# A change to a kernel

A Trainium2 kernel in raw Bass. Each change is traced through the code before it is run; then its result is given, and at the end why.

## The inputs

From the reference program:

~~~python
D_MODEL = 1024
BATCH = 1
SEQ = 256
DEPTH = 2
N_MIXERS = 2
N_META = 16
GDN_HEADS = 8
GDN_HEAD_DIM = 128
GDN_WIDTH = GDN_HEADS * GDN_HEAD_DIM
GDN_CONV = 4
CHUNK = 64
META_PAD = (-N_META) % CHUNK
SC_WIDTH = D_MODEL
SC_CONV = 3
D_FF = 2816
FFN_CONV = 3
N_LAYERS_A = (DEPTH + 1) // 2
N_LAYERS_B = DEPTH // 2
ALPHA = (2.0 * DEPTH) ** 0.25
BETA_INIT = (8.0 * DEPTH) ** -0.25
LN_EPS = 1e-5
RMS_EPS = 1e-6
L2_EPS = 1e-6
DEPTH_2 = 1
FOURIER_GROUPS = 4
FOURIER_WIDTH = D_MODEL // 2
FOURIER_GROUP_DIM = FOURIER_WIDTH // FOURIER_GROUPS
MLA_HEADS = 8
QK_NOPE_DIM = 64
QK_ROPE_DIM = 32
V_HEAD_DIM = (D_MODEL // 2) // MLA_HEADS
Q_LORA_RANK = 384
KV_LORA_RANK = 256
Q_BLOCK = 128
ROPE_THETA = 10000.0
NORM_EPS = 1e-6
N_ADA = 9
W_IN_COLS = FOURIER_WIDTH + Q_LORA_RANK + KV_LORA_RANK + QK_ROPE_DIM + 2 * D_MODEL
SPLIT_1 = FOURIER_WIDTH
SPLIT_2 = SPLIT_1 + Q_LORA_RANK
SPLIT_3 = SPLIT_2 + KV_LORA_RANK
SPLIT_4 = SPLIT_3 + QK_ROPE_DIM
_drawn_inputs = setup_inputs
def setup_inputs(seed=0):
    out = dict(first_inputs(seed))
    for name, value in second_inputs(seed + 1).items():
        if name != "x":
            out[name + "_2"] = value
    return out
def setup_inputs(seed=0):
    import zlib
    import numpy as np
    out = dict(_drawn_inputs(seed))
    spreads = {}
    factors = {'a_norm': 8.0,
     'ada_b_2': 4.644,
     'ffn1_norm_2': 8.0,
     'mix_norm_2': 8.0,
     'q_norm_2': 8.0,
     'w_q_up_2': 8.0,
     'kv_norm_2': 8.0,
     'w_kv_up_2': 4.573,
     'w_mla_out_2': 4.599,
     'ffn2_norm_2': 64.0,
     'final_norm_2': 8.847}
    for name, (base, spread) in spreads.items():
        noise = np.random.default_rng([zlib.crc32(name.encode()), seed]).standard_normal(out[name].shape)
        drawn = base * np.exp(spread * noise) if base else spread * noise
        out[name] = __import__('jax').numpy.asarray(drawn.astype(out[name].dtype))
    for name, factor in factors.items():
        out[name] = (out[name] * factor).astype(out[name].dtype)
    return out
~~~

## The kernel

This version passes the check below. Parts that the changes do not touch are left out, as marked.

~~~python
from contextlib import ExitStack
import numpy as np
import concourse.bass as bass
from concourse import mybir
F32 = mybir.dt.float32
F32R = mybir.dt.float32r
I32 = mybir.dt.int32
ALU = mybir.AluOpType
ACT = mybir.ActivationFunctionType
AX = mybir.AxisListType
P = 128
D = 1024
# ... lines 13 to 16 left out
META = 16
TOK = SEQ + META
D_FF = 2816
FT = D_FF // P
HEADS = 8
NBLK = 2 * HEADS + 1
MB = NBLK - 1
GROUPS = [(0, 4), (4, 4), (8, 4), (12, 4), (16, 1)]
ALPHA = (2.0 * 2) ** 0.25
LN_EPS, RMS_EPS, L2_EPS, NORM_EPS = 1e-5, 1e-6, 1e-6, 1e-6
# ... lines 27 to 60 left out
N_A = 262
# ... lines 62 to 64 left out
SLOTS = 4
SLOT_BLOCKS = FT // 2
U_V, U_Z = 2 * KT, 3 * KT
# ... lines 68 to 84 left out
BLOCKS_AFTER = {p.name: q.blocks for p, q in zip(PHASES, PHASES[1:])}
# ... lines 86 to 98 left out
RAW_TILES = {"a_out": 3, "down0": 2, "b_out": 3, "down1": 2}
# ... lines 100 to 116 left out
V_ANORM = _place(1)
V_ALOG = _place(NBLK)
V_DT = _place(NBLK)
# ... lines 120 to 127 left out
def build(nc, io):
    ctx = ExitStack()
    with ctx:
        sem = lambda name: ctx.enter_context(nc.semaphore(name))
# ... lines 132 to 165 left out
        small = new("small", [P, 512])
# ... lines 167 to 171 left out
        kvqm = new("kvqm", [P, 24 * META])
        zs = new("zs", [P, HEADS, N_A])
        gt = new("gt", [P, NBLK, P])
        bn = new("bn", [P, NBLK, P])
        ex_at = spot[0]
        ex = new("ex", [P, NBLK, P])
        ca = new("ca", [P, NBLK, P])
        gu = new("gu", [P, NBLK, P])
        st = new("st", [P, HEADS, P])
        assert spot[0] <= ring_at
        sqs = at("sqs", [P, 2 * NBLK, P], F32, ex_at)
        ktm = at("ktm", [P, NBLK, P], F32, xb_at)
        ot = gt
# ... lines 185 to 221 left out
        ps = [ctx.enter_context(nc.psum_tensor(f"ps{i}", [P, 512], F32)) for i in range(8)]
        raw_loaded = [sem(f"raw_loaded{s}") for s in range(SLOTS)]
        hi_split = sem("hi_split")
        lo_split = sem("lo_split")
        unit_done = sem("unit_done")
        tiles_read = sem("tiles_read")
        ld_x, ld_small, ld_pos, ld_cm, ld_ada = [sem(f"ld_x{j}") for j in range(KT // 2)], sem("ld_small"), sem("ld_pos"), sem("ld_cm"), [sem("ld_ada0"), sem("ld_ada1")]
        ld_c = sem("ld_c")
        ada_done = sem("ada_done")
        rhs_hi, rhs_ready = sem("rhs_hi"), sem("rhs_ready")
        a_tap, a_conv, a_act = sem("a_tap"), sem("a_conv"), sem("a_act")
        f_tap, f_conv, f_gate, hid_hi, hid_ready = sem("f_tap"), sem("f_conv"), sem("f_gate"), sem("hid_hi"), sem("hid_ready")
        mean_mm, xc_ready, sq_ready, var_mm, y_ready, hf_ready = (sem(n) for n in ("mean_mm", "xc_ready", "sq_ready", "var_mm", "y_ready", "hf_ready"))
        sum_ready, guess_ready, eps_ready = sem("sum_ready"), sem("guess_ready"), sem("eps_ready")
        dve_step, act_step = sem("dve_step"), sem("act_step")
        out_done = sem("out_done")
        sums = sb[:, 1, :]
        v_ready, sq_sum, rest_col, rest_row, rstd_col, rstd_row = (sem(n) for n in ("v_ready", "sq_sum", "rest_col", "rest_row", "rstd_col", "rstd_row"))
        ident = cm[:, C_IDENT, :]
        ones = cm[:, C_ONES, :]
# ... lines 242 to 248 stand in the diff
        mm_rows, rows_read, sq_dve = sem("mm_rows"), sem("rows_read"), sem("sq_dve")
        mm_v0, v0_read, vm_ready, mm_s0, mm_o0, s_ready = (sem(n) for n in ("mm_v0", "v0_read", "vm_ready", "mm_s0", "mm_o0", "s_ready"))
        mm_ks, r_ready, mm_vn, vn_ready, mm_ds, mm_o, o_read, og_ready = (sem(n) for n in ("mm_ks", "r_ready", "mm_vn", "vn_ready", "mm_ds", "mm_o", "o_read", "og_ready"))
        mods_ready, ls_sq, lat_mm, lat_y, lat_hi, lat_ready = (sem(n) for n in ("mods_ready", "ls_sq", "lat_mm", "lat_y", "lat_hi", "lat_ready"))
        four1, pf_ready, four2, f_hi, f_ready = (sem(n) for n in ("four1", "pf_ready", "four2", "f_hi", "f_ready"))
        q_mm, q_read, k_mm, k_read, v_mm, v_read = (sem(n) for n in ("q_mm", "q_read", "k_mm", "k_read", "v_mm", "v_read"))
        rope_ready, s_mm, m_ready2, p_exp, p_ready, t_mm, t_read, o_mm, o_hi, o_ready, gates_ready, lat_v, lat_guess, late_g, late_u = (sem(n) for n in ("rope_ready", "s_mm", "m_ready2", "p_exp", "p_ready", "t_mm", "t_read", "o_mm", "o_hi", "o_ready", "gates_ready", "lat_v", "lat_guess", "late_g", "late_u"))
        ld_dft, ang_ready, cs_ready, y_hi, y_lo = (sem(n) for n in ("ld_dft", "ang_ready", "cs_ready", "y_hi", "y_lo"))
        warm_ready = sem("warm_ready")
        c_ready, b_tap, lo_added = sem("c_ready"), sem("b_tap"), sem("lo_added")
        ogb = at("ogb", [P, HEADS, N_A], F32, arena)
        def wide(x):
            return x[:].rearrange("p a n -> p (a n)")[:, 0:2 * SEQ]
        def col(i):
            return vec[:, bass.ds(i, 1)]
# ... lines 264 to 273 left out
        def eps_of(eps):
            c = 316 + (eps == RMS_EPS)
            return small[:, c:c + 1]
        def ln_shift(i):
            return lambda m: col(V_LN + (2 * i + 1) * KT + m)
        def ln_gain(i):
            return lambda m: col(V_LN + 2 * i * KT + m)
# ... lines 281 to 286 left out
        def blocks_at(kind, b0, n):
            at_ = kind * MB * P + b0 * P
            return kvq[:, at_:at_ + n * P] if b0 < MB else kvqm[:, kind * P:(kind + 1) * P]
# ... lines 290 to 295 left out
        rk, rq = small[:, 360:360 + NBLK], small[:, 360 + NBLK:360 + 2 * NBLK]
# ... lines 297 to 300 left out
        def halves_at(bank, n, part=slice(0, P)):
            return bank[part, 0:n * HALF].rearrange("p (b t) -> p b t", t=HALF)
        def S_(i):
            return small[:, i * NBLK:(i + 1) * NBLK]
# ... lines 305 to 311 left out
        def split_lo(dve, t, s, blocks):
# ... lines 313 to 315 left out
            nc.vector.tensor_tensor(wlo[:, s, 0:blocks * P], raw[:, s, 0:blocks * P],
                                    whi[:, s, 0:blocks * P], ALU.subtract).then_inc(lo_split, 1)
        def steps(eng, phase, body, done=0):
            t0, n = phase.first // SLOTS, phase.units // SLOTS
            after = BLOCKS_AFTER.get(phase.name, 0)
            whole = n if after == phase.blocks else n - 1
            with eng.Fori(done, whole) as i:
                body(i + t0, i, phase.blocks)
            if whole < n:
                body(n - 1 + t0, n - 1, after)
        def bcast(row, n):
            return row.unsqueeze(1).to_broadcast([row.shape[0], n, row.shape[-1]])
        class Steps:
# ... lines 329 to 334 left out
            def after(self, n=None):
                self.eng.wait_ge(self.s, self.n if n is None else n)
# ... lines 337 to 365 left out
        def _(pool):
            for g, i in OPENS_AT.items():
                b0, n = GROUPS[g]
                pool.wait_ge(kq_read, i + 1)
                nc.gpsimd.tensor_tensor(ca[:, b0:b0 + n, :], ca[:, b0:b0 + n, :], ex[:, b0:b0 + n, :], ALU.mult).then_inc(ca_ready, 1)
                pool.wait_ge(d_exp, 2 * i + 2)
# ... lines 372 to 376 left out
            for g in range(TOP_GROUPS):
                b0, n = GROUPS[g]
# ... lines 379 to 393 left out
        def _(act):
            mine = Steps(act, act_step)
# ... lines 396 to 398 left out
            mine(nc.scalar.activation(small[:, 312:313], eps_of(LN_EPS), ACT.Silu))
# ... lines 400 to 406 left out
            def a_silu(u, p):
                act.wait_ge(tiles_read, u + (SLOTS + 1))
                nc.scalar.activation(kvq[:, bass.ds(u * 256, 256)], tb[:, p, META:TOK], ACT.Silu)
                nc.scalar.activation(kvqm[:, bass.ds(u * META, META)], tb[:, p, 0:META], ACT.Silu).then_inc(a_act, 1)
            sqs_flat = sqs[:].rearrange("p b t -> p (b t)")
            def a_square(u):
                nc.scalar.activation(sqs_flat[:, bass.ds(u * 256, 256)], kvq[:, bass.ds(u * 256, 256)], ACT.Square).then_inc(sq_gdn, 1)
            def a_kvq(i, before=True):
                for s in range(SLOTS):
# ... lines 416 to 419 left out
                    nc.scalar.activation(tb[:, s % 2, :], ps[s][:, 0:TOK], ACT.Copy,
                                         scale=col(u * 4 + (V_ACONV + 3))).then_inc(a_tap, 1)
# ... lines 422 to 428 left out
            nc.scalar.activation(S_(4), S_(3), ACT.Exp, scale=-1.0).then_inc(g_act, 1)
            nc.scalar.activation(S_(5), S_(1), ACT.Exp, scale=-1.0).then_inc(g_act, 1)
            nc.scalar.activation(S_(6), vec[:, V_ALOG:V_ALOG + NBLK], ACT.Exp).then_inc(g_act, 1)
            act.wait_ge(g_act, 1)
            nc.scalar.activation(S_(4), S_(4), ACT.Ln, bias=1.0).then_inc(g_act, 1)
            a_kvq(1)
            act.wait_ge(g_dve, 2)
            nc.scalar.activation(S_(9), S_(7), ACT.Exp).then_inc(g_act, 1)
            nc.scalar.activation(S_(10), S_(10), ACT.Exp).then_inc(g_act, 1)
            nc.scalar.activation(S_(11), S_(8), ACT.Exp).then_inc(g_act, 1)
# ... lines 439 to 444 left out
            nc.scalar.activation(sqs_flat[:, 2 * MB * P:2 * NBLK * P], kvqm[:, 0:2 * P], ACT.Square).then_inc(sq_gdn, 1)
            def a_v(u):
                s = u % SLOTS
                act.wait_ge(unit_done, u + 1)
                nc.scalar.activation(tb[:, s % 2, :], ps[s][:, 0:TOK], ACT.Copy, scale=col(u * 4 + (V_ACONV + 3))).then_inc(a_tap, 1)
            def a_next_hi(u):
                split_hi(act, u // SLOTS + 1, u % SLOTS, KT)
            for u in range(U_V, U_Z - 2):
# ... lines 453 to 455 left out
            a_v(U_Z - 2)
            mine(nc.scalar.activation(small[:, 312:313], S_(7)[:, 0:1], ACT.Exp))
            def turned(g):
                b0, n = GROUPS[g]
# ... lines 460 to 462 left out
            def copy_x(m):
                (l, g), j = m, MERGE_AT[m]
                b0, n = GROUPS[g]
# ... lines 466 to 470 left out
            def unfold(g):
                b0, n = GROUPS[g]
                act.wait_ge(gu_ready, MERGE_AT[TOP - 1, g] + 1)
                nc.scalar.activation(gu[HIGH, b0:b0 + n, HIGH], gu[HIGH, b0:b0 + n, LOW], ACT.Copy).then_inc(unfolded, 1)
            def gate_exps(g):
                b0, n = GROUPS[g]
                act.wait_ge(d_diff, OPENS_AT[g] + 1)
                nc.scalar.activation(ex[:, b0:b0 + n, :], ex[:, b0:b0 + n, :], ACT.Exp).then_inc(d_exp, 1)
                nc.scalar.activation(gt[:, b0:b0 + n, :], ps[4][:, 0:n * P].rearrange("p (b t) -> p b t", t=P), ACT.Exp).then_inc(d_exp, 1)
            def gate_second(g):
                b0, n = GROUPS[g]
# ... lines 482 to 485 left out
            def turned_rows(f):
                kind, g = ROWS[f]
                b0, n = GROUPS[g]
                act.wait_ge(mm_tr, f + 1)
                for j in range(n):
                    b = b0 + j
                    last = nc.scalar.activation(blocks_at(2, b, 1) if kind else ktm[:, b, :], ps[6][:, j * P:(j + 1) * P], ACT.Copy,
                                                scale=S_(2 if kind else 15)[:, b:b + 1])
                last.then_inc(tr_read, 1)
            def early_z(u):
                act.wait_ge(unit_done, u + 1)
                nc.scalar.activation(zs[:, u - U_Z, :], ps[u % SLOTS][:, 0:N_A], ACT.Copy).then_inc(tiles_read, 1)
                a_next_hi(u)
            def early_silu():
                act.wait_ge(tiles_read, SLOTS + U_Z + EARLY_Z)
                nc.scalar.activation(zs[:, 0:EARLY_Z, :], zs[:, 0:EARLY_Z, :], ACT.Silu)
# ... lines 502 to 508 left out
            def meta_out():
                act.wait_ge(mm_o0, 1)
                nc.scalar.activation(ot[:, MB, :], ps[6][:, 0:P], ACT.Copy).then_inc(o_read, 1)
            for j in range(len(STEPS)):
# ... lines 513 to 518 left out
                if STEPS[j][0] == 0:
                    gate_exps(STEPS[j][1])
                    gate_second(STEPS[j][1])
                    if j < 2:
                        a_next_hi(U_Z - 2 + j)
                    if j == 0:
                        act.wait_ge(a_act, U_Z - 2)
                        a_v(U_Z - 1)
                    if 0 < j <= EARLY_Z:
                        early_z(U_Z + j - 1)
                if j == SILU_TABLE:
                    mine(nc.scalar.activation(small[:, 312:313], S_(7)[:, 0:1], ACT.Silu))
                if j == SILU_V0:
                    act.wait_ge(tiles_read, SLOTS + U_Z + EARLY_Z)
                    a_silu(U_Z - 2, 0)
                if j == SILU_V1:
                    a_silu(U_Z - 1, 1)
# ... lines 536 to 545 left out
            def a_z(u):
                s = u % SLOTS
                act.wait_ge(unit_done, u + 1)
                nc.scalar.activation(zs[:, u - U_Z, :], ps[s][:, 0:N_A], ACT.Silu).then_inc(tiles_read, 1)
                split_hi(act, u // SLOTS + 1, s, KT)
            for c in range(2):
                a_z(U_Z + 2 * c + EARLY_Z)
                for q in range(2):
                    act.wait_ge(mm_vn, 2 * c + q + 1)
                    nc.scalar.activation(vn[:, 4 * q:4 * q + 4, :], ps[6 + q][:, :], ACT.Copy).then_inc(vn_ready, 1)
                a_z(U_Z + 2 * c + EARLY_Z + 1)
                if c:
                    act.wait_ge(o_read, 3)
                    nc.scalar.activation(ex[:, MB, :], ot[:, MB, :], ACT.Square)
                    nc.scalar.activation(ex[:, 0:MB:2, :], ot[:, 0:MB:2, :], ACT.Square).then_inc(sq_gdn, 1)
                for q in range(2):
                    act.wait_ge(mm_o, 2 * c + q + 1)
                    nc.scalar.activation(ot[:, 8 * q + c:8 * q + 8:2, :],
# ... lines 564 to 569 stand in the diff
                nc.scalar.activation(hhi[:, h, 0:N_A], ogb[:, h, :], ACT.Copy).then_inc(rhs_hi, 1)
            def act_hidden(name, n, taps=None):
                def body(t, i, blocks):
                    for p in range(2):
                        s0, s1 = 2 * p, 2 * p + 1
                        j = i * 2 + p
                        act.wait_ge(unit_done, t * SLOTS + (s0 + 1))
                        if taps is not None:
                            c = j + CONV_AT[name]
                            nc.scalar.activation(tb[:, p, 0:n], ps[s0][:, 0:n], ACT.Copy, scale=col(j * 3 + taps)).then_inc(f_tap, 1)
                            split_hi(act, t + 1, s0, blocks)
                            act.wait_ge(f_conv, c * 2 + 2)
                            nc.scalar.activation(sb[:, p, 0:n], tb[:, p, 0:n], ACT.Silu).then_inc(f_gate, 1)
                        else:
                            nc.scalar.activation(sb[:, p, 0:n], ps[s0][:, 0:n], ACT.Silu).then_inc(f_gate, 1)
                            split_hi(act, t + 1, s0, blocks)
# ... lines 586 to 589 left out
            def act_before_ln(i, name, n):
                phase = PH[name]
                per = 2 if phase.blocks == SLOT_BLOCKS else 1
                t0, k, after = phase.first // SLOTS, phase.units // SLOTS, BLOCKS_AFTER[name]
                if name != "a_out":
                    mine(nc.scalar.activation(small[:, 314:315], eps_of(LN_EPS), ACT.Abs_reciprocal_sqrt))
# ... lines 596 to 601 left out
                for u in range(phase.units):
                    if u == phase.units - 1:
                        square(KT - 1)
                    split_hi(act, t0 + u // SLOTS + 1, u % SLOTS, phase.blocks if u // SLOTS < k - 1 else after)
                    tiles = (u + 1) // per
                    if name == "a_out" and u == SLOTS:
# ... lines 608 to 610 left out
                        mine(nc.scalar.activation(small[:, 314:315], eps_of(LN_EPS), ACT.Abs_reciprocal_sqrt))
# ... lines 612 to 615 left out
            def act_norm(i, n, eps, shift, version=None):
                g = groups_of(n)
                if i < 4:
# ... lines 619 to 621 left out
                    nc.scalar.activation(sc(SC_GUESS, g), sc(SC_VAR, g), ACT.Abs_reciprocal_sqrt).then_inc(guess_ready, 1)
                    if i in (0, 2):
                        mine(nc.scalar.activation(small[:, 312:313], eps_of(eps), ACT.Silu))
                else:
                    act.wait_ge(var_mm, i + 1)
                    nc.scalar.activation(sc(SC_GUESS, g), first_of(5, g), ACT.Abs_reciprocal_sqrt, bias=eps_of(eps)).then_inc(guess_ready, 1)
# ... lines 628 to 642 left out
            def act_late_norm(i, left, meanwhile=None):
# ... lines 644 to 647 left out
                mine(nc.scalar.activation(small[:, 314:315], eps_of(RMS_EPS), ACT.Abs_reciprocal_sqrt))
                act.wait_ge(var_mm, i + 1)
                nc.scalar.activation(ab[:, 0, 0:SEQ], ps[5][:, 0:SEQ], ACT.Abs_reciprocal_sqrt, bias=eps_of(RMS_EPS)).then_inc(guess_ready, 1)
                mine(nc.scalar.activation(small[:, 312:313], eps_of(RMS_EPS), ACT.Silu))
# ... lines 652 to 667 left out
            def act_down_squares(name, i):
# ... lines 669 to 679 left out
                mine(nc.scalar.activation(small[:, 314:315], eps_of(RMS_EPS), ACT.Abs_reciprocal_sqrt))
                steps(act, PH[name], body)
            act_before_ln(0, "a_out", N_A)
            act_ln(0, N_A, "ln0")
# ... lines 684 to 719 left out
            act_norm(5, SEQ, RMS_EPS, sh_of(1), "rms1")
            for u in range(X_GA):
# ... lines 722 to 732 left out
                if u == X_GA - 2:
                    act.wait_ge(lat_v, 1)
                    nc.scalar.activation(wide(ab), wide(tb), ACT.Abs_reciprocal_sqrt).then_inc(lat_guess, 1)
            for j in range(5):
                act.wait_ge(lat_y, j + 1)
                nc.scalar.activation(lhi[:, j, :], lat[:, j, :], ACT.Copy, scale=col(V_QN + j)).then_inc(lat_hi, 1)
# ... lines 739 to 820 left out
            act_norm(7, SEQ, RMS_EPS, None)
        @block.vector
        def _(dve):
            mine = Steps(dve, dve_step)
            def step(instruction):
                mine(instruction)
                mine.after()
            def rsqrt(out, x, n, tmp):
                step(nc.vector.tensor_scalar(out.bitcast(I32), x.bitcast(I32), -0.5, 1597463007.0, ALU.mult, ALU.add))
                for _ in range(3):
                    step(nc.vector.tensor_tensor(tmp, out, out, ALU.mult))
                    step(nc.vector.scalar_tensor_tensor(tmp, tmp, -0.5, x, ALU.mult, ALU.mult))
                    step(nc.vector.scalar_tensor_tensor(out, tmp, 1.5, out, ALU.add, ALU.mult))
            def rhs_rest(version, k, src, n):
                dve.wait_ge(rhs_hi, RHS_AT[version] + k + 1)
                nc.vector.tensor_tensor(hlo[:, k, 0:n], src, hhi[:, k, 0:n], ALU.subtract).then_inc(rhs_ready, 1)
            nc.vector.memset(small[:, 0:1], 0.0).then_inc(tiles_read, SLOTS)
            nc.vector.memset(small[:, 316:317], LN_EPS)
            nc.vector.memset(small[:, 317:318], RMS_EPS).then_inc(eps_ready, 1)
# ... lines 840 to 847 left out
            def conv(u, s):
                t_ = tb[:, s % 2, :]
                dve.wait_ge(a_tap, u + 1)
                for j, tap in enumerate((2, 1, 0)):
                    if j:
                        dve.wait_ge(a_conv, u * 2 + j)
                    nc.vector.scalar_tensor_tensor(t_[:, j + 1:TOK], ps[s][:, 0:TOK - 1 - j], col(u * 4 + (V_ACONV + tap)),
# ... lines 855 to 865 left out
            nc.vector.tensor_copy(abm[:, :].rearrange("p (h t) -> p h t", t=META),
                                  abt[:, 0:META].unsqueeze(1).to_broadcast([P, HEADS, META])).then_inc(ab_ready, 1)
# ... lines 868 to 870 left out
            mine(nc.vector.tensor_scalar(never[:], cm[:, C_CAUSAL:C_CAUSAL_META + 1, :], -1.0, 200.0, ALU.add, ALU.mult))
            dve.wait_ge(mm_gate, 1)
            for which, at_col in ((1, 0), (2, HEADS)):
                for c in range(2):
                    mine(nc.vector.tensor_copy(S_(which)[:, c:MB:2], ps[7][:, c * 16 + at_col:c * 16 + at_col + HEADS]))
                step(nc.vector.tensor_tensor(S_(12)[:, 0:HEADS], ps[7][:, 32 + at_col:32 + at_col + HEADS],
                                             vec[:, V_HEAD:V_HEAD + HEADS], ALU.mult))
                step(nc.vector.reduce_sum(S_(which)[:, MB:NBLK], S_(12)[:, 0:HEADS], AX.X))
            step(nc.vector.tensor_tensor(S_(2), S_(2), vec[:, V_DT:V_DT + NBLK], ALU.add))
            step(nc.vector.tensor_scalar(S_(3), S_(2), -1.0, None, ALU.mult))
            nc.vector.tensor_tensor(S_(3), S_(3), S_(2), ALU.max).then_inc(g_dve, 1)
            dve.wait_ge(g_act, 4)
            step(nc.vector.scalar_tensor_tensor(S_(4), S_(2), 0.0, S_(4), ALU.max, ALU.add))
            nc.vector.scalar_tensor_tensor(S_(6), S_(4), -1.0, S_(6), ALU.mult, ALU.mult).then_inc(gl_ready, 1)
            step(nc.vector.tensor_scalar(S_(5), S_(5), 1.0, None, ALU.add))
            step(nc.vector.reciprocal(S_(2), S_(5)))
# ... lines 887 to 890 left out
            step(nc.vector.tensor_copy(S_(7), ps[7][:, 64:64 + NBLK]))
            step(nc.vector.tensor_copy(S_(8), ps[7][:, 96:96 + NBLK]))
            nc.vector.tensor_tensor(S_(10), S_(8), S_(7), ALU.subtract).then_inc(g_dve, 1)
# ... lines 894 to 906 left out
            dve.wait_ge(mm_norm, 1)
            dve.wait_ge(g_act, 7)
            nn = small[:, 320:320 + 2 * NBLK]
            step(nc.vector.tensor_scalar(small[:, 320:356].rearrange("p (r g) -> p r g", g=4), by_group(7)[:, 0:9, :], L2_EPS, None, ALU.add))
            rsqrt(small[:, 360:360 + 2 * NBLK], nn, 2 * NBLK, small[:, 400:400 + 2 * NBLK])
            mine(nc.vector.tensor_tensor(S_(12), rk, S_(2), ALU.mult))
            mine(nc.vector.tensor_scalar(S_(13), rq, float(P) ** -0.5, None, ALU.mult))
            step(nc.vector.tensor_tensor(S_(15), rk, S_(10), ALU.mult))
            nc.vector.scalar_tensor_tensor(S_(16), S_(12), -1.0, S_(9), ALU.mult, ALU.mult).then_inc(cols_ready, 1)
            for u in range(U_V + 4, U_Z - 3):
                d_v(u)
            conv(U_Z - 3, (U_Z - 3) % SLOTS)
            def gate_diff(g):
                b0, n = GROUPS[g]
                dve.wait_ge(mm_gb if g < WIDE_GATES else mm_cb, OPENS_AT[g] + 1)
                for j in range(n):
                    last = nc.vector.scalar_tensor_tensor(ex[:, b0 + j, :], ps[4][:, j * P:(j + 1) * P], S_(7)[:, b0 + j:b0 + j + 1],
                                                          never[:, int(b0 == MB), :], ALU.subtract, ALU.min)
                last.then_inc(d_diff, 1)
            def gate_products(g):
                b0, n = GROUPS[g]
                of = lambda x: x[:, b0:b0 + n, :].rearrange("p b t -> p (b t)")
                kk, kq, scale = gate_places(g)
                dve.wait_ge(d_exp, 2 * OPENS_AT[g] + 1)
# ... lines 931 to 933 left out
                for j in range(n):
                    b, at_ = b0 + j, slice(j * P, (j + 1) * P)
                    last = nc.vector.scalar_tensor_tensor(bn[:, b, :], kk[:, at_], rk[:, b:b + 1], ex[:, b, :], ALU.mult, ALU.mult)
                step(last)
                nc.vector.tensor_tensor(of(bn), of(bn), scale, ALU.mult).then_inc(m_ready, 1)
            def first_inverse(g):
                b0, n = GROUPS[g]
                dve.wait_ge(m_ready, OPENS_AT[g] + 1)
                for half in HALVES:
                    last = nc.vector.tensor_tensor(gu[half, b0:b0 + n, LOW], bn[half, b0:b0 + n, half], bcast(cm[half, C_PAIR, LOW], n), ALU.mult)
# ... lines 944 to 947 left out
            def turn_blocks(g):
                b0, n = GROUPS[g]
                nc.vector.transpose(gu[:, b0:b0 + n, HIGH], gu[:, b0:b0 + n, LOW]).then_inc(block_turned, 1)
            def take_y(m):
                (l, g), j = m, MERGE_AT[m]
                b0, n = GROUPS[g]
# ... lines 954 to 962 left out
            for j in range(len(STEPS) + 2):
# ... lines 964 to 968 left out
                if j == 2:
                    d_z(U_Z - 3)
                if j < 2:
                    conv(U_Z - 2 + j, (U_Z - 2 + j) % SLOTS)
# ... lines 973 to 976 left out
                if j == 2:
                    d_z(U_Z - 2)
                if j in LATE_SPLITS:
                    d_z(U_Z - 1 + LATE_SPLITS[j])
            for c in range(2):
                for q in range(2):
                    r = 2 * c + q
                    dve.wait_ge(mm_ks, r + 1)
                    for j in range(4):
                        h = 4 * q + j
                        b = 2 * h + c
                        last = nc.vector.scalar_tensor_tensor(rr[:, h, :], ps[4 + q][:, j * P:(j + 1) * P], S_(16)[:, b:b + 1],
                                                              blocks_at(2, b, 1), ALU.mult, ALU.add)
                    last.then_inc(r_ready, 1)
                d_z(U_Z + 2 * c + 2)
                d_z(U_Z + 2 * c + 3)
                if c == 0:
                    for q in range(2):
                        dve.wait_ge(mm_ds, q + 1)
                        dve.wait_ge(mm_o, q + 1)
                        for j in range(4):
                            h = 4 * q + j
                            last = nc.vector.scalar_tensor_tensor(st[:, h, :], st[:, h, :], S_(11)[:, 2 * h:2 * h + 1],
                                                                  ps[4 + q][:, j * P:(j + 1) * P], ALU.mult, ALU.add)
                        last.then_inc(s_ready, 1)
# ... lines 1002 to 1009 stand in the diff
                mine(nc.vector.tensor_tensor(nn[:, parity:MB:2].rearrange("p (r g) -> p r g", g=4), by_group(5)[:, 3 * parity:3 * parity + 2, :],
                                             S_(13)[:, parity:MB:2].rearrange("p (r g) -> p r g", g=4), ALU.mult))
# ... lines 1012 to 1034 stand in the diff
            def dve_ada(o, r):
                dve.wait_ge(ld_ada[r], (o // 2) * 16 + 16)
                nc.vector.scalar_tensor_tensor(ring[:, r, :], ring[:, r, :], 1.0, cb[:], ALU.mult, ALU.mult,
                                               accum_out=small[:, bass.ds(o + 440, 1)]).then_inc(ada_done, 1)
            def dve_residual(norm, name, n, off):
                phase = PH[name]
                per = 2 if phase.blocks == SLOT_BLOCKS else 1
                t0, k, after, raw_tiles = phase.first // SLOTS, phase.units // SLOTS, BLOCKS_AFTER[name], RAW_TILES[name]
                shift, squares = tb[:, 0, 0:n], sb[:, 0, 0:n]
                x_of = lambda m: xb[:, m, 0:n]
                h_of = lambda m: hf[:, m, off:off + n]
                def lo_of(u):
                    split_lo(dve, t0 + u // SLOTS + 1, u % SLOTS, phase.blocks if u // SLOTS < k - 1 else after)
                def sum_up(m):
                    if m == 0:
                        return
# ... lines 1051 to 1060 left out
                def centre_residual(m):
                    step(nc.vector.scalar_tensor_tensor(h_of(m), h_of(m), ALPHA, shift, ALU.mult, ALU.subtract))
                squared = 0
                for m in range(KT):
# ... lines 1065 to 1105 left out
                    if m == raw_tiles - 1:
# ... lines 1107 to 1110 left out
                        for j in range(raw_tiles):
# ... lines 1112 to 1114 left out
                            nc.vector.tensor_tensor(x_of(j), x_of(j), shift, ALU.subtract).then_inc(xc_ready, 1)
# ... lines 1116 to 1121 left out
            def dve_hidden(name, n, taps=None):
                def body(t, i, blocks):
                    for p in range(2):
                        s0, s1 = 2 * p, 2 * p + 1
                        j = i * 2 + p
                        if taps is not None:
                            c = j + CONV_AT[name]
                            dve.wait_ge(f_tap, c + 1)
                            nc.vector.scalar_tensor_tensor(tb[:, p, 0:n], ps[s0][:, 1:n + 1], col(j * 3 + (taps + 1)),
                                                           tb[:, p, 0:n], ALU.mult, ALU.add).then_inc(f_conv, 1)
                            dve.wait_ge(f_conv, c * 2 + 1)
                            nc.vector.scalar_tensor_tensor(tb[:, p, 0:n], ps[s0][:, 2:n + 2], col(j * 3 + (taps + 2)),
# ... lines 1134 to 1142 left out
                        nc.vector.tensor_tensor(alo[:, j, 0:n], ab[:, p, 0:n], ahi[:, j, 0:n], ALU.subtract).then_inc(hid_ready, 1)
                        split_lo(dve, t + 1, s1, blocks)
                steps(dve, PH[name], body)
            def dve_norm(i, n, src, eps, gain, shift, version=None, dst=None, meanwhile=None, between=None):
                g = groups_of(n)
                dst = xb if dst is None else dst
                def take_rest(m):
                    mine(nc.vector.tensor_tensor(xb[:, m, 0:n], xb[:, m, 0:n], ps[6][:, 0:n], ALU.subtract))
                if i < 4:
# ... lines 1152 to 1158 left out
                    nc.vector.scalar_tensor_tensor(sc(SC_VAR, g), first_of(5, g), eps, sc(SC_REST2, g), ALU.add, ALU.subtract).then_inc(v_ready, 1)
# ... lines 1160 to 1167 left out
                nc.vector.scalar_tensor_tensor(sc(SC_RSTD, g), sc(SC_TMP, g), 3.0, sc(SC_GUESS, g), ALU.subtract, ALU.mult).then_inc(rstd_col, 1)
# ... lines 1169 to 1173 left out
                for m in range(KT):
                    if i < 4 and m >= LN_AHEAD:
                        take_rest(m)
                    if i < 4:
                        mine.after()
                    nc.vector.scalar_tensor_tensor(dst[:, m, 0:n], src[:, m, 0:n], gain(m), y_, ALU.mult, ALU.mult).then_inc(y_ready, 1)
                if version:
                    for m in range(KT):
                        dve.wait_ge(rhs_hi, RHS_AT[version] + m + 1)
                        nc.vector.scalar_tensor_tensor(hlo[:, m, 0:n], xb[:, m, 0:n], shift(m), hhi[:, m, 0:n],
                                                       ALU.add, ALU.subtract).then_inc(rhs_ready, 1)
# ... lines 1185 to 1188 left out
            for i in range(4):
                mine(nc.vector.tensor_scalar(vec[:, V_LN + 2 * i * KT:V_LN + (2 * i + 1) * KT], vec[:, V_LN + 2 * i * KT:V_LN + (2 * i + 1) * KT],
                                             -0.5, None, ALU.mult))
            mine(nc.vector.tensor_scalar(vec[:, V_NORM + 3 * KT:V_NORM + 4 * KT], vec[:, V_NORM + 3 * KT:V_NORM + 4 * KT], -0.5, None, ALU.mult))
            step(nc.vector.tensor_scalar(vec[:, V_QN:V_QN + 5], vec[:, V_QN:V_QN + 5], -0.5, None, ALU.mult))
            rest_of_splits = dve_residual(0, "a_out", N_A, TOK - N_A)
            dve_ln(0, N_A, "ln0", splits=rest_of_splits)
            dve.wait_ge(c_ready, 1)
            dve_hidden("up0", N_F0, V_FCONV)
            rest_of_splits = dve_residual(1, "down0", N_F0, N_A - N_F0)
# ... lines 1199 to 1201 left out
            def b_cx(t, i, blocks):
                for p in range(2):
# ... lines 1204 to 1210 left out
                    nc.vector.tensor_scalar(xb[:, m, 0:N_B], tb[:, p, 0:N_B], col(m * 3 + V_BCONV), None, ALU.mult).then_inc(b_tap, 1)
                    dve.wait_ge(b_tap, m + 1)
                    nc.vector.scalar_tensor_tensor(xb[:, m, 0:N_B], tb[:, p, 1:N_B + 1], col(m * 3 + (V_BCONV + 1)),
                                                   xb[:, m, 0:N_B], ALU.mult, ALU.add).then_inc(f_conv, 1)
                    dve.wait_ge(f_conv, c * 2 + 1)
                    nc.vector.scalar_tensor_tensor(xb[:, m, 0:N_B], tb[:, p, 2:N_B + 2], col(m * 3 + (V_BCONV + 2)),
# ... lines 1217 to 1219 left out
            def b_gate(t, i, blocks):
                for s in range(SLOTS):
# ... lines 1222 to 1226 left out
                    nc.vector.tensor_tensor(alo[:, m, 0:N_B], ab[:, s % 2, 0:N_B], ahi[:, m, 0:N_B], ALU.subtract).then_inc(hid_ready, 1)
# ... lines 1228 to 1240 left out
            mine(nc.vector.tensor_scalar(small[:, 72 + KT:72 + 2 * KT], small[:, 72 + KT:72 + 2 * KT], -0.5, None, ALU.mult))
# ... lines 1242 to 1272 left out
            def down_squares(name, gate, norm):
                phase = PH[name]
                t0, k, after = phase.first // SLOTS, phase.units // SLOTS, BLOCKS_AFTER.get(name, 0)
# ... lines 1276 to 1279 left out
                for s in range(0, SLOTS, 2):
                    m = (k - 1) * 2 + s // 2
                    if m == KT - 1:
                        split_lo(dve, t + 1, s, after)
# ... lines 1284 to 1289 left out
                    if m < KT - 1:
                        split_lo(dve, t + 1, s, after)
                        split_lo(dve, t + 1, s + 1, after)
                        add_squares(norm, m)
                return lambda: split_lo(dve, t + 1, SLOTS - 1, after)
            def low_parts(which, version, m):
                dve.wait_ge(rhs_hi, RHS_AT[version] + m + 1)
                if m == 0:
                    nc.vector.tensor_tensor(hlo[:, :, SEQ:N_SH], shifts(which), hhi[:, :, SEQ:N_SH], ALU.subtract)
                nc.vector.scalar_tensor_tensor(hlo[:, m, 0:SEQ], hf[:, m, 0:SEQ], a_of(which)(m), hhi[:, m, 0:SEQ],
                                               ALU.mult, ALU.subtract).then_inc(rhs_ready, 1)
# ... lines 1301 to 1306 left out
            def dve_hidden_late(name, spare=None):
                def body(t, i, blocks, banks=ps, one_split=False):
                    for p in range(2):
# ... lines 1310 to 1327 left out
                        nc.vector.tensor_tensor(alo[:, j, 0:SEQ], ab[:, p, 0:SEQ], ahi[:, j, 0:SEQ], ALU.subtract).then_inc(hid_ready, 1)
# ... lines 1329 to 1388 left out
            for j in range(5):
                dve.wait_ge(lat_hi, j + 1)
                nc.vector.scalar_tensor_tensor(llo[:, j, :], lat[:, j, :], col(V_QN + j), lhi[:, j, :], ALU.mult, ALU.subtract).then_inc(lat_ready, 1)
# ... lines 1392 to 1413 left out
            for h in range(0, HEADS, 2):
# ... lines 1415 to 1421 left out
                if h == 4:
                    for g in range(4):
                        dve.wait_ge(f_hi, g + 1)
                        nc.vector.tensor_tensor(flo[:, g, :], ps[4 + g][:, 0:SEQ], fhi[:, g, :], ALU.subtract).then_inc(f_ready, 1)
# ... lines 1426 to 1432 left out
            for h in range(HEADS + 2):
# ... lines 1434 to 1453 left out
                if h >= 3 and h % 2:
                    p = (h - 3) // 2
                    dve.wait_ge(o_hi, p + 1)
                    nc.vector.tensor_tensor(olo[:, p, :], pair_bank(p)[:, 0:SEQ], ohi[:, p, :], ALU.subtract).then_inc(o_ready, 1)
            dve.wait_ge(gates_ready, 1)
            for u in range(X_MO, X_OUT + 1):
# ... lines 1460 to 1467 left out
                if u > X_MO:
                    m = 2 * (u - 1 - X_MO)
                    dve.wait_ge(y_hi, u - X_MO)
                    nc.vector.tensor_tensor(ylo[:, m:m + 2, :], xb[:, m:m + 2, 0:SEQ], yhi[:, m:m + 2, :], ALU.subtract).then_inc(y_lo, 1)
# ... lines 1472 to 1490 left out
        def _(pe):
# ... lines 1492 to 1541 left out
            def z_unit(u, k_wait=None):
                unit(u // SLOTS, u % SLOTS, KT, N_A, lambda k: hhi[:, k, TOK - N_A:TOK], lambda k: hlo[:, k, TOK - N_A:TOK], k_wait=k_wait)
# ... lines 1544 to 1567 left out
            for j in range(3):
                lhs = abm[:, :] if j == 2 else abt[:, META + j * P:META + (j + 1) * P]
# ... lines 1570 to 1575 left out
            g_ = S_(6)
            nc.tensor.matmul(ps[7][:, 64:64 + MB], cm[:, C_CAUSAL, :], g_[:, 0:MB], start=True, stop=True)
            nc.tensor.matmul(ps[7][:, 64 + MB:64 + NBLK], cm[:, C_CAUSAL_META, :], g_[:, MB:NBLK], start=True, stop=True)
            nc.tensor.matmul(ps[7][:, 96:96 + MB], ones, g_[:, 0:MB], start=True, stop=True)
            nc.tensor.matmul(ps[7][:, 96 + MB:96 + NBLK], cm[:, C_SAME_META, :], g_[:, MB:NBLK], start=True, stop=True).then_inc(mm_cum, 1)
# ... lines 1581 to 1590 left out
            def qk_sums(i0, i1):
                for i in range(i0, i1):
                    b = i if i < MB else 2 * MB if i == MB else i - 1 if i < 2 * MB + 1 else 2 * MB + 1
                    last = token_sums(7, sqs[:, b, :], i % 4, i // 4, i < 4, i + 4 >= 2 * NBLK)
                return last
            one(U_V)
            pe.wait_ge(sq_gdn, KT)
            qk_sums(0, MB)
            one(U_V + 1)
            pe.wait_ge(sq_gdn, U_V + 1)
            qk_sums(MB, 2 * NBLK).then_inc(mm_rows, 1)
# ... lines 1602 to 1604 left out
            nc.tensor.transpose(ps[7][:, P:2 * P], norms[:, :], ident).then_inc(mm_norm, 1)
            for u in range(U_V + 4, U_Z - 1):
                one(u)
            def spread(bank, b0, n, which):
                for j in range(n):
                    last = nc.tensor.transpose(bank[:, j * P:(j + 1) * P], S_(which)[:, b0 + j:b0 + j + 1].to_broadcast([P, P]), ident)
                return last
            def gate_sums(g):
                i = OPENS_AT[g]
                if i == 0:
                    pe.wait_ge(cols_ready, 1)
                else:
                    pe.wait_ge(d_exp, 2 * i)
                spread(ps[4], *GROUPS[g], 7).then_inc(mm_gb, 1)
            def gate_mm(g):
                i, (b0, n) = OPENS_AT[g], GROUPS[g]
                kk, kq, scale = gate_places(g)
                if i:
                    pe.wait_ge(m_ready, i)
                spread(scale, b0, n, 12)
# ... lines 1625 to 1631 left out
            def turn_rows(f):
                kind, g = ROWS[f]
                b0, n = GROUPS[g]
                if f == 0:
                    pe.wait_ge(m_ready, WIDE_GATES)
# ... lines 1637 to 1643 left out
            def x_mm(m):
                (l, g), j = m, MERGE_AT[m]
                b0, n = GROUPS[g]
# ... lines 1647 to 1652 left out
                else:
                    pe.wait_ge(tiles_read, SLOTS + U_Z + j + 1)
                for b in range(b0, b0 + n):
                    to = slice((b - b0) * HALF, (b - b0 + 1) * HALF)
                    if l == TOP:
                        last = nc.tensor.matmul(ps[j % 2][HIGH, to], bn[LOW, b, HIGH], gt[LOW, b, LOW], start=True, stop=True)
                        continue
                    for half in HALVES:
                        last = nc.tensor.matmul(ps[j % 2][half, to], bn[half, b, half], gu[half, b, HIGH], start=True, stop=True)
                last.then_inc(mm_x, 1)
            def y_mm(m):
                (l, g), j = m, MERGE_AT[m]
                b0, n = GROUPS[g]
                pe.wait_ge(x_copied, j + 1)
                if j == 0:
                    pe.wait_ge(tiles_read, SLOTS + U_Z + EARLY_Z)
                else:
                    pe.wait_ge(gu_ready, j if j < 3 else j - 1)
                if j == 3:
                    pe.wait_ge(m_ready, len(GROUPS))
                    pe.wait_ge(kq_read, len(GROUPS))
# ... lines 1674 to 1681 left out
            def turn(g):
                i = TURN_AT[g]
                b0, n = GROUPS[g]
                pe.wait_ge(gu_ready, MERGE_AT[TOP - 1, g] + 1)
                if i < 2:
                    pe.wait_ge(m_ready, WIDE_GATES)
# ... lines 1688 to 1694 left out
            def meta_v0():
                pe.wait_ge(gu_ready, MERGE_AT[3, 4] + 1)
                pe.wait_ge(tr_read, ROWS.index((1, 4)) + 1)
                for half in HALVES:
                    last = nc.tensor.matmul(ps[4][half, 0:P], gu[half, MB, LOW], v_b(MB)[half, :], start=True, stop=True)
                last.then_inc(mm_v0, 1)
            def meta_s0():
                pe.wait_ge(vm_ready, 1)
                pe.wait_ge(tr_read, len(ROWS_AT))
                for q in range(2):
                    nc.tensor.matmul(ps[6 - 2 * q][:, :], ktm[:, MB, :], rr[:, 4 * q:4 * q + 4, :], start=True, stop=True).then_inc(mm_s0, 1)
            def meta_o0():
                pe.wait_ge(v0_read, 1)
                pe.wait_ge(s_ready, 1)
                nc.tensor.matmul(ps[6][:, 0:P], vn[:, 7, :], ca[:, MB, :], start=True, stop=True).then_inc(mm_o0, 1)
            def ks_mm(c):
                if c == 0:
                    pe.wait_ge(o_read, 1)
# ... lines 1713 to 1720 left out
            for j in range(len(STEPS) + 2):
# ... lines 1722 to 1728 left out
                if l == 0:
# ... lines 1730 to 1732 left out
                    if j == 0:
                        one(U_Z - 1)
                    if j + 1 < WIDE_GATES:
                        gate_sums(g + 1)
                    if 0 < j <= EARLY_Z:
                        z_unit(U_Z - 1 + j)
# ... lines 1739 to 1749 left out
            for c in range(2):
                if c:
                    ks_mm(c)
                z_unit(U_Z + 2 * c + EARLY_Z)
                if c == 0:
                    pe.wait_ge(gu_ready, len(MERGE_AT))
                    pe.wait_ge(gu_clear, TOP_GROUPS)
                    pe.wait_ge(qg_ready, len(GROUPS))
                    pe.wait_ge(tr_read, len(ROWS_AT))
                for q in range(2):
                    pe.wait_ge(r_ready, 2 * c + q + 1)
                    pe.wait_ge(o_read, 1 if c == 0 else 1 + q + 1)
# ... lines 1762 to 1765 left out
                z_unit(U_Z + 2 * c + EARLY_Z + 1)
# ... lines 1767 to 1776 left out
                        last = nc.tensor.matmul(ps[6 + q][:, j * P:(j + 1) * P], vn[:, h, :], ca[:, 2 * h + c, :], start=False, stop=True)
                    last.then_inc(mm_o, 1)
            for parity in range(2):
                pe.wait_ge(o_read, 3 + 2 * parity)
                if parity:
                    pe.wait_ge(sq_dve, 1)
                pe.wait_ge(sq_gdn, U_V + 2 + parity)
                for i, b in enumerate(range(parity, NBLK, 2)):
                    last = token_sums(5, ex[:, b, :], i % 4, 3 * parity + i // 4, parity == 0 and i < 4, parity == 1 and i >= 4)
            last.then_inc(mm_rows, 1)
            def o_norms(k):
                if k == 2:
                    pe.wait_ge(rows_read, 2)
                    nc.tensor.transpose(ps[5][:, P:2 * P], norms[:, :], ident).then_inc(mm_norm, 1)
            z_unit(U_Z + 7, o_norms)
# ... lines 1792 to 1798 stand in the diff
                    def k_wait(k):
                        if h0 + k in upto:
                            pe.wait_ge(hid_ready, HID_AT[name.replace("down", "up")] + h0 + k + 1)
                    return k_wait
                def wide_half(t, s, also=None):
                    h0 = SLOT_BLOCKS * (s % 2)
                    both = ps[s - s % 2][:, 0:2 * SEQ]
                    pe.wait_ge(lo_split, t * SLOTS + (s + 1))
                    if s % 2 == 0:
                        pe.wait_ge(tiles_read, t * SLOTS + (s + 1))
                    k_wait = also or (wait_for(h0, range(FT)) if s < 2 else None)
                    for k in range(SLOT_BLOCKS):
                        if k_wait is not None:
                            k_wait(k)
                        w = slice(k * P, (k + 1) * P)
                        end = s % 2 == 1 and k == SLOT_BLOCKS - 1
# ... lines 1815 to 1893 left out
            first_step(t0, N_A, "gdn", until=SLOTS - 1)
            shift_mm(0, N_A)
            for u in range(SLOTS - 1, 2 * SLOTS):
                unit(t0 + u // SLOTS, u % SLOTS, KT, N_A, lambda k: hhi[:, k, 0:N_A], lambda k: hlo[:, k, 0:N_A])
            last_tile_mm(0, N_A)
            stream(PH["up0"], N_A, "ln0")
# ... lines 1900 to 2182 left out
~~~

## The check

Each version is built for the chip and then run in the instruction-level simulator with its race detector on. The run must end, and the outputs must be finite and agree with the reference within bounds. A version can fail by a data race, a semaphore race, a deadlock, NaN or inf, wrong values, a read of memory that it has not written, or a refusal by the build. The simulator fills memory that was never written with NaN and refuses most reads of bytes that still belong to an earlier tile.

## Change 1, to the kernel above

~~~diff
--- before.py
+++ after.py
@@ -242,7 +242,7 @@
         def v1(i):
             return vec[:, i:i + 1] if isinstance(i, int) else vec[:, bass.ds(i, 1)]
         mm_ab, ab_ready, mm_gate, g_dve, g_act, gl_ready, mm_cum = (sem(n) for n in ("mm_ab", "ab_ready", "mm_gate", "g_dve", "g_act", "gl_ready", "mm_cum"))
-        sq_gdn, mm_norm, cols_ready, d_diff, d_exp, m_ready = (sem(n) for n in ("sq_gdn", "mm_norm", "cols_ready", "d_diff", "d_exp", "m_ready"))
+        sq_gdn, mm_norm, cols_ready, og_var, og_guess, d_diff, d_exp, m_ready = (sem(n) for n in ("sq_gdn", "mm_norm", "cols_ready", "og_var", "og_guess", "d_diff", "d_exp", "m_ready"))
         mm_gb, mm_cb, mm_tr, tr_read, mm_x, mm_y, tu_ready, gu0_ready, qg_ready = (sem(n) for n in ("mm_gb", "mm_cb", "mm_tr", "tr_read", "mm_x", "mm_y", "tu_ready", "gu0_ready", "qg_ready"))
         gu_ready, mm_turn, unfolded, gu_clear, ca_ready, kq_read = sem("gu_ready"), sem("mm_turn"), sem("unfolded"), sem("gu_clear"), sem("ca_ready"), sem("kq_read")
         block_turned, x_copied = sem("block_turned"), sem("x_copied")
@@ -564,6 +564,9 @@
                                          ps[6 + q][:, :].rearrange("p (b t) -> p b t", t=P), ACT.Copy).then_inc(o_read, 1)
             act.wait_ge(o_read, 5)
             nc.scalar.activation(ex[:, HEADS + 1:MB:2, :], ot[:, HEADS + 1:MB:2, :], ACT.Square).then_inc(sq_gdn, 1)
+            mine(nc.scalar.activation(small[:, 314:315], eps_of(RMS_EPS), ACT.Abs_reciprocal_sqrt))
+            act.wait_ge(og_var, 1)
+            nc.scalar.activation(small[:, 360:360 + NBLK], small[:, 320:320 + NBLK], ACT.Abs_reciprocal_sqrt).then_inc(og_guess, 1)
             a_z(U_Z + 7)
             for h in range(HEADS):
                 act.wait_ge(og_ready, h + 1)
@@ -1002,8 +1005,19 @@
             d_z(U_Z + 6)
             dve.wait_ge(o_read, 4)
             nc.vector.tensor_tensor(ex[:, 1:HEADS:2, :], ot[:, 1:HEADS:2, :], ot[:, 1:HEADS:2, :], ALU.mult).then_inc(sq_dve, 1)
+            weighted = {}
+            def weight(h):
+                dve.wait_ge(o_read, 4 + (h > 3))
+                dve.wait_ge(tiles_read, SLOTS + U_Z + h + 1)
+                weighted[h] = mine(nc.vector.scalar_tensor_tensor(
+                    ogb[:, h, 6:N_A].rearrange("p (c t) -> p c t", t=P), ot[:, 2 * h:2 * h + 2, :], col(V_ANORM),
+                    zs[:, h, 6:N_A].rearrange("p (c t) -> p c t", t=P), ALU.mult, ALU.mult))
+            for h in range(4):
+                weight(h)
             dve.wait_ge(mm_rows, 2)
             nc.vector.tensor_copy(norms[:, :], ps[5][:, 0:P]).then_inc(rows_read, 1)
+            weight(4)
+            weight(5)
             dve.wait_ge(mm_norm, 2)
             nn = small[:, 320:320 + NBLK]
             for parity in range(2):
@@ -1012,23 +1026,26 @@
             mine(nc.vector.tensor_tensor(nn[:, MB:NBLK], by_group(5)[:, 2, 0:1], S_(13)[:, MB:NBLK], ALU.mult))
             mine.after()
             step(nc.vector.tensor_tensor(nn, nn, S_(13), ALU.mult))
-            step(nc.vector.tensor_scalar(nn, nn, 1.0 / P, RMS_EPS, ALU.mult, ALU.add))
-            rsqrt(small[:, 360:360 + NBLK], nn, NBLK, small[:, 400:400 + NBLK])
-            nc.vector.tensor_tensor(S_(12), small[:, 360:360 + NBLK], S_(13), ALU.mult).then_inc(cols_ready, 1)
-            for g in (4, 0, 1, 2, 3):
-                b0, n = GROUPS[g]
-                dve.wait_ge(mm_gb, len(GROUPS) + (1 if g == 4 else g + 2))
-                step(nc.vector.tensor_tensor(bn[:, b0:b0 + n, :], ot[:, b0:b0 + n, :],
-                                             ps[[1, 4, 5, 6, 0][g]][:, 0:n * P].rearrange("p (b t) -> p b t", t=P), ALU.mult))
-                if g == 4:
-                    step(nc.vector.scalar_tensor_tensor(
-                        ogb[:, :, 0:6], bn[:, MB, :].rearrange("p (h t) -> p h t", t=META)[:, :, META - 6:META],
-                        col(V_ANORM), zs[:, :, 0:6], ALU.mult, ALU.mult))
-                else:
-                    for h in (2 * g, 2 * g + 1):
-                        nc.vector.scalar_tensor_tensor(
-                            ogb[:, h, 6:N_A].rearrange("p (c t) -> p c t", t=P), bn[:, 2 * h:2 * h + 2, :], col(V_ANORM),
-                            zs[:, h, 6:N_A].rearrange("p (c t) -> p c t", t=P), ALU.mult, ALU.mult).then_inc(og_ready, 1)
+            nc.vector.tensor_scalar(nn, nn, 1.0 / P, RMS_EPS, ALU.mult, ALU.add).then_inc(og_var, 1)
+            weight(6)
+            dve.wait_ge(og_guess, 1)
+            guess, guess_ = small[:, 360:360 + NBLK], small[:, 400:400 + NBLK]
+            step(nc.vector.tensor_tensor(guess_, guess, guess, ALU.mult))
+            step(nc.vector.tensor_tensor(guess_, guess_, nn, ALU.mult))
+            step(nc.vector.scalar_tensor_tensor(guess_, guess_, 3.0, guess, ALU.subtract, ALU.mult))
+            nc.vector.scalar_tensor_tensor(S_(12), guess_, -0.5, S_(13), ALU.mult, ALU.mult).then_inc(cols_ready, 1)
+            weight(7)
+            meta_of = lambda x: x.rearrange("p (h t) -> p h t", t=META)[:, :, META - 6:META]
+            step(nc.vector.scalar_tensor_tensor(ogb[:, :, 0:6], meta_of(ot[:, MB, :]), col(V_ANORM), zs[:, :, 0:6], ALU.mult, ALU.mult))
+            dve.wait_ge(mm_gb, len(GROUPS) + 1)
+            step(nc.vector.tensor_tensor(ogb[:, :, 0:6], ogb[:, :, 0:6], meta_of(ps[0][:, 0:P]), ALU.mult))
+            for g in range(4):
+                dve.wait_ge(mm_gb, len(GROUPS) + g + 2)
+                mine.after(weighted[2 * g + 1])
+                for h, k in ((0, 1), (1, 1)) if g == 0 else ((2 * g, 2),):
+                    heads = ogb[:, h:h + k, 6:N_A]
+                    nc.vector.tensor_tensor(heads, heads, ps[[7, 4, 5, 6][g]][:, (h % 2) * 2 * P:(h % 2 + k) * 2 * P].rearrange("p (h t) -> p h t", t=2 * P),
+                                            ALU.mult).then_inc(og_ready, k)
             d_z(U_Z + 7)
             for h in range(HEADS):
                 rhs_rest("gdn", h, ogb[:, h, :], N_A)
@@ -1792,7 +1809,7 @@
             pe.wait_ge(tiles_read, SLOTS + U_Z + KT)
             pe.wait_ge(cols_ready, 2)
             for g in (4, 0, 1, 2, 3):
-                spread(ps[[1, 4, 5, 6, 0][g]], *GROUPS[g], 12).then_inc(mm_gb, 1)
+                spread(ps[[7, 4, 5, 6, 0][g]], *GROUPS[g], 12).then_inc(mm_gb, 1)
             def down(name, n, norm=None):
                 t0 = PH[name].first // SLOTS
                 def wait_for(h0, upto):
~~~

### Trace

1. The diff, hunk by hunk.
- Semaphores: `og_var` and `og_guess` are added.
- ACT: before `a_z(U_Z + 7)` come a table-warming write of `small[:, 314:315]`, a wait on `og_var`, and an `Abs_reciprocal_sqrt` from `small[:, 320:337]` to `small[:, 360:377]` that increments `og_guess`.
- DVE, first part: `weight(h)` writes `ogb[:, h, 6:262]` from `ot`, `zs` and `col(V_ANORM)`. Heads 0 to 3 come before `mm_rows`, 4 and 5 before `mm_norm`.
- DVE, second part: the bit-trick `rsqrt` becomes a guess from ACT plus one Newton step. `bn` is no longer written. The spread banks multiply `ogb` in place, and `og_ready` rises by `k`.
- PE: the spread of group 0 moves from `ps[1]` to `ps[7]`.

2. Counts for z. `U_Z` is 24 (`3 * KT`, KT 8) and SLOTS is 4. ACT's loop runs `a_z(U_Z + 2 * c + EARLY_Z)` and the next unit for c = 0, 1, and then `a_z(U_Z + 7)`, so EARLY_Z is 3. Early units give 29 to 31 on `tiles_read`, units 3 to 6 give 32 to 35, and unit 7 gives 36. `weight(h)` waits for 4 + 24 + h + 1, which is 29 for h = 0, 32 for h = 3 and 36 for h = 7. The numbers match the units.

3. Does `weight(0)` read `zs` before its Silu? `early_z` increments on a plain Copy, and `early_silu` carries no increment. The count 29 alone would therefore admit raw z. The other wait is `dve.wait_ge(o_read, 4 + (h > 3))`. The fourth `o_read` is an ACT copy at c = 1, q = 0, which ACT issues after the early Silu and after `a_z` of unit 6. The Trainium skill's PSUM page says that the ScalarE queue is strict FIFO, and an increment attached to an engine instruction fires on completion. The raw z is covered by that wait.

4. `ot` for the weights. `o_read` gets 1 from `meta_out`, 2 and 3 from c = 0, and 4 and 5 from c = 1. Count 4 means odd blocks 1 to 7 are in, and the even ones came earlier. Heads 0 to 3 use blocks 0 to 7. Heads 4 to 7 wait for 5. The reads are ordered. ACT's last Square only reads `ot` and writes `ex`.

5. `ogb` is now written earlier than before, so what did its bytes hold? It lies `at ... arena`, and the lines that place buffers there are left out. After count 4, PE may still be running the q = 1, c = 1 matmuls on `vn`, `ca` and other operands for heads 4 to 7. The early writes are heads 0 to 3, the first 4 × 262 × 4 = 4192 bytes. If `kvq` begins the arena, blocks of heads 4 to 7 at c = 1 begin at block 9 in a kind, byte 4608, clear of the write. If `vn` were there, heads 4 to 7 would lie at bytes 2048 to 4096 and would collide. No printed line puts `vn` there. This stays open as the principal risk. From `weight(4)` on, `o_read` 5 means that all `mm_o` work is done.

6. Can ACT and DVE block each other? ACT waits for `og_var` before `a_z(U_Z + 7)`. DVE reaches `og_var` after weights 0 to 5 (at most 34 on `tiles_read`, `o_read` 5), `mm_rows` 2 and `mm_norm` 2. `mm_rows` needs `sq_gdn` U_V + 3, whose Square precedes ACT's wait, and `sq_dve`, which precedes the weights. `mm_norm` comes from `o_norms` in `z_unit(U_Z + 7, o_norms)`, waiting for `rows_read` 2, which DVE gives after weight 3. None of this needs `a_z(U_Z + 7)`.
Then `weight(6)` needs 35, already given. `og_guess` follows `og_var`. `weight(7)` needs 36, that is unit 7. Its lo split should come from a `d_z` one round earlier, since `d_z(U_Z + 7)` matches ACT's split for step `u // SLOTS + 1`; the body of `d_z` is left out. PE's spread waits for 36 and for `cols_ready` 2, which precedes `weight(7)`. No cycle appears.

7. The small columns. DVE writes `nn` at 320 to 336, ends with `.then_inc(og_var, 1)`, and reads it again only after `og_guess`, which covers its own write. ACT overwrites 360 to 376, the old `rk`, whose readers in `gate_products` are earlier DVE instructions. `guess_` is at 400 to 416. Each Newton instruction is a `step`, so it waits for completion. That matters because the Trainium skill's VectorE page warns that a same-engine read after write needs a semaphore. `S_(12)` is columns 204 to 220 and touches neither.

8. Arithmetic. With g the guess and v = `nn`: `guess_` = g²v, then (g²v − 3)·g, then × −0.5 × `S_(13)`. That is g(1.5 − 0.5g²v) times `S_(13)`, one Newton step and the old final factor. v is a sum of squares scaled plus RMS_EPS, so it is positive. One step squares the relative error of a table guess. `dve_norm` uses the same form, `3.0, sc(SC_GUESS, g), ALU.subtract, ALU.mult`.

9. Banks for the spread. PE's list gives group 4 to `ps[0]`, 0 to `ps[7]`, 1 to `ps[4]`, 2 to `ps[5]`, 3 to `ps[6]`. DVE reads `ps[0]` for meta and `[7, 4, 5, 6][g]`. They agree. `mm_gb` 6 is meta and 7 to 10 are groups 0 to 3, which `len(GROUPS) + g + 2` matches.
`ps[7]` last held `mm_o` for q = 1, and ACT read it at `o_read` 5. ACT's `tiles_read` 36 comes later, and PE waits for it. `ps[5]` was read by DVE before `cols_ready` 2.

10. Could PE's next phase overwrite a spread bank early? `first_step(..., "gdn", until=SLOTS - 1)` is left out, but its operands are built per head behind `og_ready`. `ps[0]` is read in a `step` before any `og_ready`. `ps[7]` lies outside the slot banks 0 to 3, so early a_out matmuls for head 0 need not touch it while head 1 is being read. This move removes an exposure that `ps[1]` would have had.

11. Shapes of the products. For g = 0, (0, 1) reads columns 0 to 255 and (1, 1) reads 256 to 511. For g = 3, (6, 2) reads 0 to 511 as [P, 2, 256] against `ogb[:, 6:8, 6:262]`. Block 2h + c in the spread is token half c of head h, matching the weight's `(c t)`. Each instruction has one PSUM input, as the VectorE limit requires.
Increments are 1, 1, 2, 2, 2, total 8, and ACT's `h + 1` waits pass at 1 to 8. Raising by 2 only after both heads are written is safe.

12. Waits on weights. `mine.after(weighted[2 * g + 1])` needs `mine` to return its number; the body of `Steps` is left out. If it returned None, `after` would take `self.n`, a later count already issued, which still holds. Columns 0 to 5 have a `step` on both passes, and `zs[:, :, 0:6]` is read after the wait for 36. The last reads, `rhs_rest`, follow ACT's `rhs_hi`, which follows `og_ready`. `bn` loses its late writer and its late readers together.

13. Weighing. No printed line yields a certain fault. The riskiest new access is the early write of `ogb[:, 0:4, 6:262]`. For its inputs it is closed by `dve.wait_ge(o_read, 4 + (h > 3))`, but for the arena's earlier tenant only as far as the unseen placement allows. Were it to fail, a data race there would be met first. The forecast is a pass.

Verdict before the run: it passes the check (chance of passing: 76 in 100).

### Result

The version passed the check. It also gave the right result on a Trainium2 chip.

## Why change 1 passed

A near version failed with a data race:

~~~text
PsumBankConflict: PSUM bank conflict (core 0): PE WRITE(ps1) and the earlier DVE READ(ps1) both use PSUM bank 1, partitions 0-31, and nothing orders them: the earlier instruction is DVE instruction #307 and engine PE is only synchronized with DVE instructions through #306.
Prior Instruction I-3557 : DVE TensorTensor out=[dt.float32@ogb_109_set+268:[[2096, 128], [1, 256]]] in=[dt.float32@ogb_109_set+268:[[2096, 128], [1, 256]], dt.float32@ps1_set+256:[[512, 128], [1, 256]]] op=AluOpType.mult  update:S[og_ready]++1
[cut]
~~~

From that version to this one:

~~~diff
--- before.py
+++ after.py
@@ -1045,5 +1045,5 @@
                 for h, k in ((0, 1), (1, 1)) if g == 0 else ((2 * g, 2),):
                     heads = ogb[:, h:h + k, 6:N_A]
-                    nc.vector.tensor_tensor(heads, heads, ps[[1, 4, 5, 6][g]][:, (h % 2) * 2 * P:(h % 2 + k) * 2 * P].rearrange("p (h t) -> p h t", t=2 * P),
+                    nc.vector.tensor_tensor(heads, heads, ps[[7, 4, 5, 6][g]][:, (h % 2) * 2 * P:(h % 2 + k) * 2 * P].rearrange("p (h t) -> p h t", t=2 * P),
                                             ALU.mult).then_inc(og_ready, k)
             d_z(U_Z + 7)
@@ -1810,5 +1810,5 @@
             pe.wait_ge(cols_ready, 2)
             for g in (4, 0, 1, 2, 3):
-                spread(ps[[1, 4, 5, 6, 0][g]], *GROUPS[g], 12).then_inc(mm_gb, 1)
+                spread(ps[[7, 4, 5, 6, 0][g]], *GROUPS[g], 12).then_inc(mm_gb, 1)
             def down(name, n, norm=None):
                 t0 = PH[name].first // SLOTS
~~~

The place it could most easily have broken is the bank of the group 0 spread. Head 0's product increments `og_ready` by 1 while head 1's product still has to read the second half of the same bank. `og_ready` at 1 lets ACT make head 0's `hhi`, and PE's next phase can start from that.

In the near version the bank was `ps1`. Its message names PE WRITE(ps1) against DVE READ(ps1) by the TensorTensor at `ps1_set+256`, 256 columns, which updates `og_ready` by 1: the head 1 product. PE was synchronized only through DVE #306, one instruction before #307; likely #306 is head 0's product. The writing PE instruction is cut from the message, likely a unit of the phase started by `first_step(t0, N_A, "gdn", until=SLOTS - 1)`.

Here both sides use `ps[[7, 4, 5, 6, 0][g]]` and `ps[[7, 4, 5, 6][g]]`, so group 0 lies outside the unit banks `ps[u % SLOTS]`, 0 to 3. Group 4's `ps[0]` is read under `step` before any `og_ready`. The rule, from the message and the skill's PSUM page: two engines must not use one bank and quadrant unordered.

The trace in hindsight. Step 10 decided it: `ps[7]` is outside the slot banks, and the move from `ps[1]` removes an exposure, as the near run showed.

Step 6 gave a reason that agrees with the printed lines: "Its lo split should come from a `d_z` one round earlier, since `d_z(U_Z + 7)` matches ACT's split for step `u // SLOTS + 1`". For unit 31 that split is for step 8, while unit 31 itself is in step 7, so its own lo split comes one round earlier, as the step says.

Step 7 is inexact in "Each Newton instruction is a `step`": the last one, which writes `S_(12)`, is not. It increments `cols_ready`, for which PE waits before it reads `S_(12)`, so nothing breaks.

Steps 5, 6, 10 and 12 rested on left-out lines: the arena's tenants, `d_z`, `first_step` and `Steps`. The pass settles the doubt of step 5 for the simulator's race detector, and the chip gave the right result; it does not show where the tenants lie.

To carry over. When a change releases a consumer after only part of a PSUM bank has been read, check that the engine released cannot write that bank next, and trace which banks its next phase uses.
